# A change to a kernel

A Trainium2 kernel in Tile. Each change is traced through the code before it is run; then its result is given, and at the end why.

## The inputs

From the reference program:

~~~python
D_MODEL = 1024
BATCH = 1
SEQ = 256
DEPTH = 1
RET_HEADS = 4
RET_V_DIM = D_MODEL // 2 // RET_HEADS
RET_QK_DIM = RET_V_DIM // 2
RET_CHUNK = 128
ATT_HEAD_DIM = 64
ATT_HEADS = D_MODEL // 2 // ATT_HEAD_DIM
DILATED_CONFIGS = ((128, 1), (512, 4), (2048, 16))
N_EXPERTS = 16
EC_CAPACITY_FACTOR = 2
D_FF_EXPERT = 2048
RET_QK_W = RET_HEADS * RET_QK_DIM
RET_V_W = RET_HEADS * RET_V_DIM
ATT_W = ATT_HEADS * ATT_HEAD_DIM
MIX_WIDTH = RET_V_W + ATT_W
IN_PROJ_WIDTH = 2 * RET_QK_W + 2 * RET_V_W + 3 * ATT_W
RMS_EPS = 1e-6
GN_EPS = 1e-5
MASK_VALUE = -1e30
DEPTH_2 = 2
POOL_GROUPS = 4
POOL_GROUP_DIM = 128
POOL_WIDTH = POOL_GROUPS * POOL_GROUP_DIM
POOL_WINDOWS = (2, 4, 8, 16)
LRU_HEADS = 10
LRU_HEAD_DIM = 128
LRU_WIDTH = LRU_HEADS * LRU_HEAD_DIM
CONV_WIDTH = 4
LRU_C = 8.0
D_FF = 2816
EPS = 1e-6
IN_WIDTH = POOL_WIDTH + 2 * LRU_WIDTH + 2 * D_MODEL
_drawn_inputs = setup_inputs
def setup_inputs(seed=0):
    out = dict(first_inputs(seed))
    for name, value in second_inputs(seed + 1).items():
        if name != "x":
            out[name + "_2"] = value
    return out
def setup_inputs(seed=0):
    import zlib
    import numpy as np
    out = dict(_drawn_inputs(seed))
    spreads = {}
    factors = {'g_pre_mix': 3.035,
     'g_post_ffn': 8.0,
     'norm_ffn1_2': 5.054,
     'norm_mix_2': 3.944,
     'pool_b_2': 51.052,
     'conv_b_2': 3.479,
     'lru_b_a_2': 49.927,
     'lru_b_x_2': 38.147,
     'norm_ffn2_2': 5.966,
     'final_norm_2': 8.734}
    for name, (base, spread) in spreads.items():
        noise = np.random.default_rng([zlib.crc32(name.encode()), seed]).standard_normal(out[name].shape)
        drawn = base * np.exp(spread * noise) if base else spread * noise
        out[name] = __import__('jax').numpy.asarray(drawn.astype(out[name].dtype))
    for name, factor in factors.items():
        out[name] = (out[name] * factor).astype(out[name].dtype)
    return out
~~~

## The kernel

This version passes the check below. Parts that the changes do not touch are left out, as marked.

~~~python
import math
from contextlib import ExitStack
import concourse.bass as bass
import concourse.tile as tile
from concourse import mybir
from concourse.masks import make_identity
F32 = mybir.dt.float32
F32R = mybir.dt.float32r
I32 = mybir.dt.int32
AF = mybir.ActivationFunctionType
OP = mybir.AluOpType
AX = mybir.AxisListType
PSUM = bass.MemoryType.PSUM
P = 128
D = 1024
KT = 8
S = 256
RA, RB = 4, 4
RATE = 0.5
PM = 4
# ... lines 21 to 23 left out
def half(n):
    return slice(n * 512, (n + 1) * 512)
def tok(t):
    return slice(t * P, (t + 1) * P)
class K:
    def __init__(s, ctx, tc):
        s.ctx, s.tc, s.nc = ctx, tc, tc.nc
        s.cp = ctx.enter_context(tc.tile_pool(name="const", bufs=1))
# ... lines 32 to 38 stand in the diff
        s.mhalf = s.cp.tile([P, 1], F32, name="mhalf")
        s.nc.vector.memset(s.mhalf, -0.5)
    def unit(s, view, t=None):
        if t is None:
            t = s.ring.tile([P, 2048], F32, tag="w", name="w")
        if len(view.shape) == 4:
            t = t.rearrange("p (a b c) -> p a b c", a=view.shape[1], b=view.shape[2])
        elif len(view.shape) == 3:
            a, b = view.shape[1:]
            t = t[:, : a * b].rearrange("p (a b) -> p a b", a=a)
        else:
            t = t[:, : view.shape[1]]
        for i in range(view.shape[1]) if len(view.shape) == 4 else (slice(None),):
            s.udma = s.nc.sync.dma_start(t[:, i], view[:, i])
        if s.front:
            s.queue(s.udma, s.front)
            s.front = None
        return t
    def block(s, view):
        s.nblock += 1
        sh = view.shape
        if s.nblock % 3 == 0 and s.nblock < 18 or s.nblock > 18:
            h = sh[1] // 2
            return [s.unit(view[:, i * h:(i + 1) * h]) for i in range(2)]
        t = s.ringb.tile([P, 4096], F32, tag="w", name="w")
        if len(sh) == 3:
            t = t.rearrange("p (a b) -> p a b", a=sh[1])
        s.udma = s.nc.sync.dma_start(t, view)
# ... lines 67 to 77 stand in the diff
        t = s.wp.tile([P, 2, n], F32R, tag="w", name="hl")
        if len(shape) == 3:
            t = t.rearrange("p i (a b) -> p i a b", a=shape[1])
        a = s.nc.scalar.activation(t[:, 0], src, AF.Copy)
        b = (eng or s.nc.vector).tensor_tensor(t[:, 1], src, t[:, 0].bitcast(F32), OP.subtract)
        if s.after:
            for i, j in zip((a, b), s.after):
                s.queue(i, j)
        s.parts = (a, b)
        return t[:, 0], t[:, 1]
    def queue(s, ins, behind):
        s.tc.add_manual_dep(ins.ins, behind.ins.name, mybir.DependencyInfo(mybir.DependencyClass.NoSync, mybir.DependencyReason.DATA))
    def mm3(s, out, st, mv, start, stop):
# ... lines 91 to 94 left out
        if s.behind:
            s.queue(a, s.behind)
    def bank(s, tag, shape=(512,)):
        return s.ps.tile([P, *shape], F32, tag=tag, name=tag, bufs=4 if tag == "acc" else 2)
    def accs(s):
        return [[s.bank("acc") for n in range(2)] for t in range(2)]
    def tokmm(s, acc, st, w, first, last, ts=(0, 1), ns=(0, 1)):
        for n in ns:
            for t in ts:
                s.mm3(acc[t][n], (st[0][:, tok(t)], st[1][:, tok(t)]), (w[0][:, half(n)], w[1][:, half(n)]), first, last)
    def finish(s, acc, t, pairs, a, b):
# ... lines 106 to 136 left out
        V = s.nc.vector
# ... lines 138 to 148 left out
    def load_rows(s, group, eng):
        rows = s.pd.tile([P, P], F32, tag="rows", name="rows", bufs=2)
        r = 0
        for _, v in group:
            yield rows, eng.dma_start(rows[r:r + v.shape[0], :], v)
            r += v.shape[0]
    def cols(s, group, rows, name):
        nc = s.nc
        res = {}
        n = sum(v.shape[0] for _, v in group)
        pt = s.bank("tr")
        nc.tensor.transpose(pt[:, :n], rows[:n, :], s.ident[:n, :n])
# ... lines 161 to 163 left out
        for k, v in group:
            res[k] = c[:, r:r + v.shape[0]]
            r += v.shape[0]
        res["all"] = c
        return res
    def consts(s):
        nc = s.nc
        V = nc.vector
        N = 2 * S
        di = s.tmp(I32)
        nc.gpsimd.iota(di.rearrange("p (t j) -> p t j", t=2), pattern=[[-P, 2], [1, S]], base=0, channel_multiplier=-1)
        d = s.tmp()
        V.tensor_copy(d, di)
        r12 = s.pe.tile([P, 2048], F32, tag="yg", name="r12")[:, :2 * N].rearrange("p (a n) -> p a n", a=2)
        dl = s.pa.tile([P, 2, N], F32, tag="dl", name="dl")
        s.r1, s.r2, s.dist, s.lnn = r12[:, 0, :], r12[:, 1, :], dl[:, 0, :], dl[:, 1, :]
# ... lines 180 to 185 stand in the diff
            mi = s.tmp(I32)
            V.tensor_scalar(mi, di, b, None, OP.bitwise_and)
            mf = s.tmp()
            V.tensor_copy(mf, mi)
            V.scalar_tensor_tensor(n, mf, 0.0, n, OP.is_equal, OP.add)
        V.tensor_scalar(s.lnn, n, 0.0, -1e30, OP.is_equal, OP.mult)
        for c in (2.0, 3.0):
            q = s.tmp()
            V.tensor_scalar(q, n, c, math.log(c), OP.is_equal, OP.mult)
            V.tensor_tensor(s.lnn, s.lnn, q, OP.add)
    def tmp(s, dt=F32):
        return s.pd.tile([P, 512], dt, tag="tmp", name="tmp", bufs=6)
    def ada(s, I, i, u):
        return s.block(I["w_ada"][0, u * 512:(u + 1) * 512, i * D:(i + 1) * D].rearrange("(a p) n -> p a n", p=P))
    def mod_bank(s, I, i):
        pt = s.bank("up")
        for u in range(2):
            w = s.ada(I, i, u)
            for a in range(4):
                for n in range(2):
                    r = 32 * (2 * (a % 2) + n)
                    k = 4 * u + a
                    s.nc.tensor.matmul(pt[r:r + 32, :], s.cb[:, k, :], w[a // 2][:, a % 2, half(n)], start=k < 2, stop=k > 5)
        m = s.tmp()
        s.nc.vector.tensor_copy(m, pt)
        return m
    def mod_cols(s, I, i):
        V = s.nc.vector
        m = s.mod_bank(I, i)
        tp = s.bank("tr", (4, P))
        for j in range(4):
            s.nc.tensor.transpose(tp[:, j, :], m[:, tok(j)], s.ident)
        mc = s.sm.tile([P, 2, 4], F32, tag="mc", name="mc", bufs=4)
        v = tp.rearrange("p j (a n r) -> p a n j r", a=2, n=2)[:, :, :, :, 0]
        V.tensor_tensor(mc, s.bada[:, 8 * i:8 * i + 8].rearrange("p (n j) -> p n j", n=2), v[:, 0], OP.add)
        V.tensor_tensor(mc, mc, v[:, 1], OP.add)
        return mc.rearrange("p n j -> p (n j)")
    def pieces(s, src):
        sh = list(src.shape)
        if len(sh) == 3:
            m = 512 // sh[2]
            vs = [src[:, i:i + m, :] for i in range(0, sh[1], m)]
        else:
            vs = [src[:, i:i + 512] for i in range(0, sh[1], 512)]
        res = []
        for v in vs:
            t = s.wp.tile([P, 2, 512], F32R, tag="w", name="hl")
            if len(sh) == 3:
                t = t.rearrange("p i (a b) -> p i a b", a=v.shape[1])
            s.nc.scalar.activation(t[:, 0], v, AF.Copy)
            s.npiece += 1
            eng = s.nc.gpsimd if s.npiece % PM == 0 else s.nc.vector
# ... lines 238 to 266 stand in the diff
        xn = s.pa.tile([P, D], F32, tag="xn", name="xn", bufs=2)
        ss = s.sm.tile([P, 3], F32, tag="ss", name="ss")[:, :2]
        for n in range(2):
            nc.scalar.activation(xn[:, half(n)], x[:, t, half(n)], AF.Square, accum_out=ss[:, n:n + 1])
        y, q = s.rstd(ss, D, 1e-6)
        for n in range(2):
            nc.vector.tensor_scalar(xn[:, half(n)], x[:, t, half(n)], y, q, OP.mult, OP.mult)
        return xn
    def residual(s, t, x, src, g, y):
        nc = s.nc
        p = s.pa.tile([P, D], F32, tag="xn", name="p", bufs=2)
        for n in range(2):
            nc.vector.tensor_tensor(p[:, half(n)], src[n], g[:, half(n)], OP.mult)
        for n in range(2):
            nc.vector.scalar_tensor_tensor(x[:, t, half(n)], p[:, half(n)], y, x[:, t, half(n)], OP.mult, OP.add)
    def rms(s, src, out=None, behind=None):
        ss = s.sm.tile([P, 3], F32, tag="ss", name="ss")[:, :len(src)]
        junk = s.tmp()
        for n, i in enumerate(src):
            s.nc.scalar.activation(junk[:, :i.shape[1]], i, AF.Square, accum_out=ss[:, n:n + 1])
        y, q = s.rstd(ss, D, 1e-6, behind)
        out = y if out is None else out
        s.nc.vector.tensor_tensor(out, y, q, OP.mult)
        return out
    def first(s, I, mid):
        nc, tc = s.nc, s.tc
        V, A, G, T = nc.vector, nc.scalar, nc.gpsimd, nc.tensor
        pa, pd, pe, sm = s.pa, s.pd, s.pe, s.sm
        x = s.cp.tile([P, 2, D], F32, name="x")
        rows = s.rows
        for t in range(2):
            nc.sync.dma_start(x[:, t, :], I["x"][0, tok(t), :])
        group = [(n, rows(I[n])) for n in ("c", "g_pre_mix", "g_pre_ffn", "b_ada")]
        c0 = s.cols(group, [r for r, _ in s.load_rows(group, A)][0], "cols0")
        s.bada = c0["b_ada"]
        lg = sm.tile([P, 8], F32, name="lg", bufs=1)
        for i, n in enumerate(("ret_decay_fwd", "ret_decay_bwd")):
            A.dma_start(lg[:, 4 * i:4 * i + 4], s.bcast(I[n], 4))
        wr = sm.tile([P, KT, 16], F32, name="wr", bufs=1)
        A.dma_start(wr.rearrange("p (q r) e -> p q (r e)", r=4), I["w_router"][0].rearrange("(q p r) e -> p q (r e)", p=P, r=4))
        sc = s.sc = sm.tile([P, KT], F32, name="sc", bufs=1)
        A.activation(sc, c0["c"], AF.Silu)
        s.cb = sm.tile([P, KT, 32], F32, name="cb", bufs=1, tag="cb")
# ... lines 310 to 315 stand in the diff
        for hf in range(4):
            for r in range(4):
                T.matmul(pt[32 * hf:32 * hf + 32, r, :], fourth[:, r, :], v[:, hf, :], start=True, stop=True)
        fcol = sm.tile([P, 4, 14], F32, name="fcol", bufs=1)
        V.tensor_copy(fcol, pt)
        s.fcol = fcol.rearrange("p r k -> p k r")
        xn = [s.norm_rows(t, x) for t in range(2)]
        xT = []
        for k in range(0, KT, 2):
            pt = s.bank("acc", (2, S))
            for j in range(2):
                for t in range(2):
                    T.transpose(pt[:, j, tok(t)], xn[t][:, tok(k + j)], s.ident)
            xT.append(pt)
        sc_m = s.mod_cols(I, 1)
        am = sm.tile([P, KT], F32, name="am", bufs=1)
        V.scalar_tensor_tensor(am, sc_m, 1.0, c0["g_pre_mix"], OP.add, OP.mult)
        NH = S + 2
        hx = [pd.tile([P, KT * NH], F32R, tag=n, name=n) for n in ("hh", "hl")]
        h = [i.rearrange("p (k n) -> p k n", k=KT) for i in hx]
        for k in range(KT):
            src = xT[k // 2][:, k % 2, :]
            A.activation(h[0][:, k, :S], src, AF.Identity, scale=am[:, k:k + 1])
            V.scalar_tensor_tensor(h[1][:, k, :S], src, am[:, k:k + 1], h[0][:, k, :S].bitcast(F32), OP.mult, OP.subtract)
        t4 = lambda tag, sh: pa.tile([P, *sh], F32, tag=tag, name=tag)
        aq, ak, av = t4("aq", (4, S)), t4("ak", (4, S)), t4("av", (2, 512))
        rqk, rv, rg = t4("rqk", (4, S)), t4("rv", (2, 512)), t4("rg", (4, S))
        wv = I["w_in"][0].rearrange("(k p) f -> p k f", p=P)
        wide = lambda c: s.block(wv[:, :, c * 512:(c + 1) * 512])
        us = {}
        def chan(c, j, n):
# ... lines 347 to 350 left out
            for q in range(2):
                w, = s.pieces(us[c // 2][q][:, :, o:o + P])
                for k in range(4):
                    kk = 4 * q + k
                    s.mm3(pt, (w[0][:, k, :], w[1][:, k, :]), (h[0][:, kk, :n], h[1][:, kk, :n]), kk == 0, kk == KT - 1)
            return pt
        us = {c: wide(c) for c in (5, 3, 4)}
        pts = [s.bank("up") for t in range(2)]
        for q in range(2):
            for i, w in enumerate(s.pieces(us[5][q])):
                k = 4 * q + i
                for t in range(2):
                    s.mm3(pts[t], (h[0][:, k, tok(t)], h[1][:, k, tok(t)]), (w[0][:, 0, :], w[1][:, 0, :]), k == 0, k == KT - 1)
        for t in range(2):
            A.activation(av[:, t, :], pts[t], AF.Copy)
        for c, dst in ((6, aq), (8, ak)):
            for j in range(2):
                A.activation(dst[:, j, :], chan(c, j, S), AF.Copy)
        s.consts()
        a, e, z, z2, p, q = [sm.tile([P, 8], F32, name=f"lt{i}", bufs=1) for i in range(6)]
        V.tensor_scalar(a, lg, -1.0, None, OP.mult)
        V.tensor_tensor(a, a, lg, OP.min)
        A.activation(e, a, AF.Exp)
        s.log1p(p, e, z, z2, q)
        V.scalar_tensor_tensor(lg, lg, 0.0, p, OP.min, OP.subtract)
        dk = pe.tile([P, 2048], F32, tag="dk", name="dk").rearrange("p (h n) -> p h n", h=4)
        for hd in range(4):
            V.tensor_scalar(dk[:, hd, :], s.r1, lg[:, hd:hd + 1], None, OP.mult)
# ... lines 379 to 385 stand in the diff
        def shift(c):
            pt = s.bank("tr", (S,))
            for k in range(KT):
                for n in range(2):
                    r = 32 * (2 * (k % 2) + n)
                    o = (c[n] % 2) * S
                    T.matmul(pt[r:r + 32, :], shb[:, k, :], us[c[n] // 2][k // 4][:, k % 4, o:o + S], start=k < 2, stop=k > 5)
            m = s.tmp()[:, :S]
            V.tensor_copy(m, pt)
            tp = s.bank("tr", (2, P))
            for j in range(2):
                T.transpose(tp[:, j, :], m[:, tok(j)], s.ident)
            b = sm.tile([P, 2, 2], F32, tag="shc", name="shc", bufs=2)
            v = tp.rearrange("p j (a n r) -> p a n j r", a=2, n=2)[:, :, :, :, 0]
# ... lines 400 to 403 left out
        for n, dst in enumerate((aq, ak)):
            for j in range(2):
                V.tensor_scalar(dst[:, j, :], dst[:, j, :], bq[:, n, j:j + 1], None, OP.add)
        bv = shift((10, 11)).rearrange("p n j -> p (n j)")
        ya = pa.tile([P, 4, S], F32, tag="ya", name="ya")
        att = {}
        def att_a(p):
            pts = [s.bank("acc") for i in range(2)]
            for t in range(2):
                for i in range(2):
                    r = slice(64 * i, 64 * i + 64)
# ... lines 415 to 432 left out
        def att_b(p):
            for i in range(2):
                w = att[p][i]
                tp = s.bank("tr", (2, S))
# ... lines 437 to 461 left out
        def ret_v(hd, v):
            tp = s.bank("tr", (2, P))
# ... lines 464 to 466 left out
        def ret_b(hd):
            py = s.bank("acc", (2, P))
            pr = prs[hd].rearrange("p (s t) -> p s t", s=2)
            for t in range(2):
                for st in range(2):
                    T.matmul(py[:, t, :], pr[:, st, tok(t)], rv[:, st, tok(hd)], start=st == 0, stop=st == 1)
# ... lines 473 to 476 left out
            A.activation(ysb[:, :, tok(hd)], py, AF.Copy)
        v8, y8, q8 = [sm.tile([P, 8], F32, name=n, bufs=1) for n in ("v8", "y8", "q8")]
        def ret_n(hd):
            c = slice(2 * hd, 2 * hd + 4)
            V.tensor_scalar(v8[:, c], mv[:, c, 1], 1e-5, None, OP.add)
            G.tensor_tensor(y8[:, c], v8[:, c], s.mhalf.to_broadcast([P, 4]), OP.pow)
# ... lines 483 to 486 left out
            for d in (hd, hd + 1):
                for t in range(2):
                    o = ysb[:, t, tok(d)]
                    i = 2 * d + t
                    V.tensor_scalar(o, o, mv[:, i, 0:1], y8[:, i:i + 1], OP.subtract, OP.mult)
        def ret_y(hd):
            pt = s.bank("tr")[:, :S]
            for t in range(2):
                T.transpose(pt[:, tok(t)], ysb[:, t, tok(hd)], s.ident)
            f = rg[:, hd, :]
            V.tensor_tensor(f, pt, f, OP.mult)
            A.activation(y[0][:, hd, :], f, AF.Copy)
            V.tensor_tensor(y[1][:, hd, :], f, y[0][:, hd, :].bitcast(F32), OP.subtract)
# ... lines 500 to 513 stand in the diff
                5: [(att_a, 3), (att_c, 1)], 6: [(att_b, 2)], 7: [(att_c, 2)], 8: [(att_b, 3), (ret_a, 0)], 9: [(att_c, 3), (ret_a, 1)],
                10: [(ret_v, 0), (ret_v, 1)], 11: [(ret_b, 0)], 12: [(ret_v, 2), (ret_v, 3), (ret_b, 1)],
                13: [(ret_b, 2), (ret_n, 0)], 14: [(ret_b, 3)], 15: [(ret_n, 2)]}
        att_a(0)
        for n, c in enumerate((7, 9, 0, 1, 2, 3, 4, 5)):
            for j in range(2):
                i = 2 * n + j
                pt = chan(c, j, NH)
                sca = 0.125 if c == 1 else 1.0
                b = sm.tile([P, 1], F32, tag="bcol", name="bcol", bufs=4)
                A.activation(b, pt[:, S:S + 1], AF.Copy, scale=sca)
                if c in (2, 3):
                    rvt[2 * (c - 2) + j] = dst = s.tmp()[:, :S]
                else:
                    dst = {7: aq[:, 2 + j, :], 9: ak[:, 2 + j, :], 0: rqk[:, j, :], 1: rqk[:, 2 + j, :],
                           4: rg[:, j, :], 5: rg[:, 2 + j, :]}[c]
                A.activation(dst, pt[:, :S], AF.Silu if c in (4, 5) else AF.Identity, bias=b, scale=sca)
# ... lines 531 to 533 left out
                if i == 5:
                    gm = yg[:, D:]
                    nc.sync.dma_start(gm, s.bcast(I["g_post_mix"], D))
                    s.mod_sum_rows(accm[2], gm)
                if i == 9:
                    bf = s.mod_sum_cols(3, accm[3])
                if i == 13:
                    sc_f = s.mod_sum_cols(4, accm[4])
                    af = sm.tile([P, KT], F32, name="af", bufs=1)
                    V.scalar_tensor_tensor(af.rearrange("p (q r) -> p q r", r=4), sc_f, 1.0, s.fcol[:, :2, :], OP.add, OP.mult)
                    bf = bf.rearrange("p q r -> p (q r)")
# ... lines 545 to 550 left out
        for c in (1, 0):
            wu[2 * c], wu[2 * c + 1] = s.block(I["w_out"][0, c * 512:(c + 1) * 512, :].rearrange("(j p) n -> p j n", p=P))
        y = [pd.tile([P, KT * NH], F32R, tag=n, name="y" + n)[:, :KT * S].rearrange("p (k n) -> p k n", k=KT) for n in ("hh", "hl")]
        acc = s.accs()
        def mmo(k, ws, first, last, ts=(0, 1)):
            for n in range(2):
                for t in ts:
                    s.mm3(acc[t][n], (y[0][:, k, tok(t)], y[1][:, k, tok(t)]), ws[n], first, last)
        for c in (2, 3):
            for j in range(2):
                k = 2 * c + j
                A.activation(y[0][:, k, :], ya[:, k - 4, :], AF.Copy)
                G.tensor_tensor(y[1][:, k, :], ya[:, k - 4, :], y[0][:, k, :].bitcast(F32), OP.subtract)
# ... lines 564 to 566 left out
        pt = s.bank("up", (16,))
        wrs = sm.tile([P, 16], F32, name="wrs", bufs=1)
        V.tensor_reduce(wrs, wr.rearrange("p k e -> p e k"), AX.X, OP.add)
        T.matmul(pt, one, wrs, start=True, stop=True)
# ... lines 571 to 573 left out
        G.iota(io, pattern=[[1, 32]], base=1, channel_multiplier=0)
        iof = sm.tile([P, 1, 32], F32, name="iof", bufs=1)
        V.tensor_copy(iof[:, 0, :], io)
        ne = 16
        ones = s.tmp()[:ne, :S]
        V.memset(ones, 1.0)
        ret_y(3)
# ... lines 581 to 600 stand in the diff
        def logits(t):
            xT = [s.tmp().rearrange("p (j t) -> p j t", j=4) for hf in range(2)]
            for hf in range(2):
                pt = s.bank("acc", (4, P))
                for j in range(4):
                    T.transpose(pt[:, j, :], s.quads(x[:, t, :], 4 * hf + j), s.ident)
                if hf:
                    V.tensor_copy(xT[hf], pt)
                else:
                    A.activation(xT[hf], pt, AF.Copy)
            pl = s.bank("up", (ne,))
            for k in range(KT):
                T.matmul(pl, xT[k // 4][:, k % 4, :], awr[:, k, :], start=k == 0, stop=k == KT - 1)
            y2[t] = s.rms([x[:, t, half(n)] for n in range(2)])
            V.scalar_tensor_tensor(lt[:, t, :], pl, y2[t], bwr, OP.mult, OP.add)
            V.tensor_reduce(mx[:, t:t + 1], lt[:, t, :], AX.X, OP.max, negate=True)
# ... lines 617 to 703 stand in the diff
            y = s.rms([i for i, _ in src], yx[:, t:t + 1], s.pin)
            for n, (i, o) in enumerate(src):
                a = V.tensor_tensor(i, i, s.gf[:, o], OP.mult)
                if s.pin and n:
                    s.queue(a, s.pin)
            def add():
                for i in range(2):
                    o = x[:, t, half(i)]
                    s.pin = V.scalar_tensor_tensor(o, bank[i], y, o, OP.mult, OP.add)
                    if t:
                        s.queue(s.pin, s.xs)
            return add
        return x, end
# ... lines 717 to 731 stand in the diff
            for q in range(2):
# ... lines 733 to 738 stand in the diff
                        k = 4 * q + r
                        xk = xe[k // 2][:, k % 2, ec] if e else x0[:, k, :]
                        for g in range(4):
                            col = u[2 * r + g // 2].rearrange("p (c a j) -> p a c j", a=2, j=4)[:, g % 2]
                            T.matmul(gu[i][32 * g:32 * g + 32, :], xk, col, start=k == 0, stop=k == KT - 1)
            h = s.tmp()
            A.activation(h, gu[0], AF.Silu)
            if e == 1:
                steps = later()
                ye, s.gf = next(steps)
            elif e == 2:
                next(steps)
            elif e:
                mid()
            if e:
                for t in range(2):
                    fin(t)
            V.tensor_tensor(h, h, gu[1], OP.mult)
            pt = s.bank("tr", (4, P))
            hj = h.rearrange("p (c j) -> p j c", j=4)
            for j in range(4):
# ... lines 760 to 765 stand in the diff
                    for n in range(2):
                        T.matmul(py[t][n], s.ident, ye[t][:, half(n)], start=True, stop=False)
# ... lines 768 to 791 stand in the diff
                res = [([], py[t]) for t in range(2)]
                for t in range(2):
                    for n in range(2):
                        r = slice(64 * n, 64 * n + 64)
                        T.matmul(py[t][n], gT[r, tok(t)], pr[r, :], start=False, stop=True)
                        res[t][0].append((py[t][n], half(n)))
            def fin(t, e=e, gT=gT, pr=pr):
                for n in range(2):
                    pt = s.bank("tr")
                    r = slice(64 * n, 64 * n + 64)
                    T.matmul(pt, gT[r, tok(t)], pr[r, :], start=True, stop=True)
                    if e == 0:
                        V.tensor_copy(ye[t][:, half(n)], pt)
                    else:
                        V.tensor_tensor(ye[t][:, half(n)], ye[t][:, half(n)], pt, OP.add)
        return res
    def open2(s):
        ctx, tc = s.ctx, s.tc
        s.wp = ctx.enter_context(tc.tile_pool(name="wp", bufs=9, reuse_waits="tile"))
        s.sm = ctx.enter_context(tc.tile_pool(name="small", bufs=3, reuse_waits="tile"))
        s.hp = ctx.enter_context(tc.tile_pool(name="hp", bufs=1, reuse_waits="tile"))
        s.mp = ctx.enter_context(tc.tile_pool(name="mp", bufs=1, reuse_waits="tile"))
    def work(s, tag, shape=(S,), dt=F32):
        bufs = {"a": 10, "e": 10, "v": 4, "th": 2, "uc": 5, "gw": 4, "t": 1, "ug": 1, "gs": 2, "vs": 2}[tag]
        return s.mp.tile([P, *shape], dt, tag=tag, name=tag, bufs=bufs)
    def hilo(s, src):
        hi, lo = s.work("a", dt=F32R), s.work("e", dt=F32R)
        s.hi = s.nc.scalar.activation(hi, src, AF.Copy)
        s.nc.vector.tensor_tensor(lo, src, hi.bitcast(F32), OP.subtract)
# ... lines 821 to 823 left out
    def norm(s, t, x, upd, g, xn=None, both=False):
        nc = s.nc
        if xn is None:
            xn = s.hp.tile([P, D], F32, tag="xn", name="xn", bufs=1)
# ... lines 828 to 845 left out
    def cols_h(s, t, n, xn, h, behind=None):
        nc = s.nc
        pt = s.bank("tr", (4, P))
# ... lines 849 to 855 left out
    def boundary(s, x, end, upd, stage):
# ... lines 857 to 862 left out
        xn = s.norm(0, x, upd, g)
# ... lines 864 to 881 left out
        pt = s.bank("up", (2, S))
        stage.head(0, pt, 0, 14)
        xn = s.norm(1, x, upd, g)
# ... lines 885 to 887 left out
        stage.after = s.cols_h(1, 1, xn, h, s.mm)
# ... lines 889 to 891 left out
        pt = s.bank("up", (2, S))
# ... lines 893 to 913 left out
        V = nc.vector
# ... lines 915 to 925 left out
class FFN:
# ... lines 927 to 937 left out
        self.us, self.w0 = self.units(0), [[], []]
# ... lines 939 to 958 left out
        pt = s.bank("tr", (2, P))
# ... lines 960 to 965 left out
    def up(self, c):
        s, nc = self.s, self.s.nc
        us = self.units(c)
# ... lines 969 to 986 left out
        self.acc = s.accs()
# ... lines 988 to 1003 left out
class Mixer:
# ... lines 1005 to 1012 left out
        s, V = self.s, self.s.nc.vector
        self.h = h
        self.w0 = [self.gw(c) for c in range(2)]
# ... lines 1016 to 1032 left out
    def proj(self, u, j, eng=None):
        pt = self.s.bank("up")[:, :S]
        self.s.chanmm(pt, self.s.split(u[:, :, tok(j)], eng), self.h)
        return pt
    def pool_tile(self, u, j, gi):
        s = self.s
        V, A, G = s.nc.vector, s.nc.scalar, s.nc.gpsimd
        W = 2 << gi
        pt = self.proj(u, j)
        up = s.work("uc", (16 + S,))
# ... lines 1043 to 1045 left out
        for b in range(gi + 1):
            nx = s.work("uc", (16 + S,))
            sh = 1 << b
# ... lines 1049 to 1058 left out
        V, po = s.nc.vector, self.po[gi]
# ... lines 1060 to 1065 left out
        pt = self.proj(u, j)
# ... lines 1067 to 1069 left out
    def conv(self, hd):
        s = self.s
        V, A = s.nc.vector, s.nc.scalar
# ... lines 1073 to 1080 left out
        for src, o, eng in ((g, gs, s.nc.gpsimd), (v, vs, V)):
# ... lines 1082 to 1084 left out
    def gates(self, hd):
        s = self.s
        V, A = s.nc.vector, s.nc.scalar
# ... lines 1088 to 1098 left out
        self.exp = A.activation(aa, th[:, 0, :], AF.Exp, scale=col(self.l4), bias=col(self.l4))
# ... lines 1100 to 1117 left out
        pt = s.bank("up", (2, S))
# ... lines 1119 to 1125 left out
    def run(self):
        s, nc, H = self.s, self.s.nc, self.H
        V, A, G = nc.vector, nc.scalar, nc.gpsimd
# ... lines 1129 to 1148 left out
        s.after = None
        for c in range(5):
# ... lines 1151 to 1171 left out
            if c == 0:
                acc = s.accs()
# ... lines 1174 to 1204 left out
        acc = s.accs()
# ... lines 1206 to 1227 left out
        def turn(c):
            tp = s.bank("tr", (2, S))
# ... lines 1230 to 1253 left out
def launch(tc, I, out):
    nc = tc.nc
    with ExitStack() as ctx:
# ... lines 1257 to 1264 left out
        with ExitStack() as c1:
            s.c1, s.c0 = c1, ExitStack()
            s.pd = c1.enter_context(tc.tile_pool(name="pd", bufs=1))
            s.sm = c1.enter_context(tc.tile_pool(name="small1", bufs=4))
            s.pa = c1.enter_context(tc.tile_pool(name="pa", bufs=1))
            s.ringb = s.c0.enter_context(tc.tile_pool(name="ringb", bufs=RB))
            s.pe = s.c0.enter_context(tc.tile_pool(name="pe", bufs=1))
            s.wp = s.c0.enter_context(tc.tile_pool(name="wpa", bufs=4))
# ... lines 1273 to 1289 left out
            mid = lambda: next(step, None)
# ... lines 1291 to 1335 left out
~~~

## The check

Each version is built for the chip and then run in the instruction-level simulator with its race detector on. The run must end, and the outputs must be finite and agree with the reference within bounds. A version can fail by a data race, a semaphore race, a deadlock, NaN or inf, wrong values, a read of memory that it has not written, or a refusal by the build. The simulator fills memory that was never written with NaN and refuses most reads of bytes that still belong to an earlier tile. Tile gives a tile its slot at its first write; tiles of one tag take their slots in the order in which the code first writes them, while other ready work may be reordered; a deadlock over slots is found when the kernel is built.

## Change 1, to the kernel above

~~~diff
--- before.py
+++ after.py
@@ -32,7 +32,7 @@
         s.ring = ctx.enter_context(tc.tile_pool(name="ring", bufs=RA))
         s.ringb = None
         s.after = s.behind = s.front = s.pin = None
-        s.nblock = s.npiece = 0
+        s.nblock = s.npiece = s.nx = 0
         s.ps = ctx.enter_context(tc.tile_pool(name="ps", bufs=2, space=PSUM))
         s.ident = s.cp.tile([P, P], F32, name="ident")
         make_identity(tc.nc, s.ident)
@@ -67,11 +67,12 @@
         h = sh[1] // 2
         return [t[:, :h], t[:, h:]]
     def xblock(s, v, cut=1):
-        t = s.ringx.tile([P, 8192], F32, tag="w", name="w")
-        m = 8192 // cut
+        s.nx += 1
+        t = (s.ringx if s.nx % 3 else s.ringy).tile([P, 8192], F32, tag="w", name="w")[:, :v.shape[1]]
+        m = v.shape[1] // cut
         for i in range(cut):
             s.udma = s.nc.sync.dma_start(t[:, i * m:(i + 1) * m], v[:, i * m:(i + 1) * m])
-        return [t[:, i:i + 1024] for i in range(0, 8192, 1024)]
+        return [t[:, i:i + 1024] for i in range(0, v.shape[1], 1024)]
     def split(s, src, eng=None):
         shape = list(src.shape)
         n = math.prod(shape[1:])
@@ -180,6 +181,8 @@
         V.tensor_scalar(s.r1, d, 0.0, None, OP.max)
         V.tensor_scalar(s.r2, d, -1.0, 0.0, OP.mult, OP.max)
         V.tensor_tensor(s.dist, s.r1, s.r2, OP.add)
+        s.early = s.sm.tile([P, P], F32, name="early", bufs=1)
+        V.tensor_scalar(s.early, s.r2[:, :P], 0.0, None, OP.is_gt)
         n = s.tmp()
         V.tensor_scalar(n, s.dist, 64.0, None, OP.is_le)
         for b in (3, 15):
@@ -238,29 +241,35 @@
             eng.tensor_tensor(t[:, 1], v, t[:, 0].bitcast(F32), OP.subtract)
             res.append((t[:, 0], t[:, 1]))
         return res
-    def mod_row(s, I, i, acc, eng):
-        s.nc.gpsimd.memset(acc, 0.0)
-        eng.dma_start(acc[0:1, :], I["b_ada"][0:1, i * D:(i + 1) * D])
-    def mod_unit(s, w, u, acc, first):
-        for a in range(2):
-            c = s.sc[:, 2 * u + a:2 * u + a + 1]
-            if first and u + a == 0:
-                s.nc.vector.tensor_scalar(acc, w[:, a, :], c, None, OP.mult)
-            else:
-                s.nc.vector.scalar_tensor_tensor(acc, w[:, a, :], c, acc, OP.mult, OP.add)
-    def mod_sum_cols(s, i, acc):
-        pt = s.bank("acc", (KT, 2))
-        for k in range(KT):
-            s.nc.tensor.matmul(pt[:, k, :], s.quads(acc, k), s.one[:, :2], start=True, stop=True)
+    def mod_half(s, w, u, m, bias=None):
+        V = s.nc.vector
+        pt = s.bank("up")
+        for a in range(4):
+            for n in range(2):
+                r = 32 * (2 * (a % 2) + n)
+                s.nc.tensor.matmul(pt[r:r + 32, :], s.cb[:, 4 * u + a, :], w[a // 2][:, a % 2, half(n)], start=a < 2, stop=a > 1)
+        if u:
+            V.tensor_tensor(m, pt, m, OP.add)
+        elif bias is not None:
+            V.tensor_tensor(m, pt, bias, OP.add)
+        else:
+            V.tensor_copy(m, pt)
+    def mod_sum_cols(s, i, m):
+        V = s.nc.vector
+        tp = s.bank("tr", (4, P))
+        for r in range(4):
+            s.nc.tensor.transpose(tp[:, r, :], m.rearrange("p (c r) -> p r c", r=4)[:, r, :], s.ident)
         mc = s.sm.tile([P, 2, 4], F32, tag="mc", name="mc", bufs=4)
-        s.nc.vector.tensor_tensor(mc, s.fcol[:, 2 + 2 * i:4 + 2 * i, :], pt.rearrange("p (q r) o -> p q r o", r=4)[:, :, :, 0], OP.add)
+        v = tp.rearrange("p j (a n r) -> p a n j r", a=2, n=2)[:, :, :, :, 0]
+        V.tensor_tensor(mc, s.fcol[:, 2 + 2 * i:4 + 2 * i, :], v[:, 0], OP.add)
+        V.tensor_tensor(mc, mc, v[:, 1], OP.add)
         return mc
     def quads(s, ap, k):
         return ap.rearrange("p (q c r) -> p q r c", r=4, c=P)[:, k // 4, k % 4, :]
-    def mod_sum_rows(s, acc, out):
+    def mod_sum_rows(s, m, out):
         for n in range(2):
             pt = s.bank("acc")
-            s.nc.tensor.matmul(pt, s.one, acc[:, half(n)], start=True, stop=True)
+            s.nc.tensor.matmul(pt, s.sel[:, n, :], m, start=True, stop=True)
             s.nc.vector.tensor_tensor(out[:, half(n)], pt, out[:, half(n)], OP.mult)
     def norm_rows(s, t, x):
         nc = s.nc
@@ -310,6 +319,14 @@
         V.tensor_copy(s.cb, sc[:, :, None].to_broadcast([P, KT, 32]))
         one = s.one = sm.tile([P, P], F32, name="one", bufs=1)
         V.memset(one, 1.0)
+        s.sel = sm.tile([P, 2, P], F32, name="sel", bufs=1)
+        nc.gpsimd.memset(s.sel, 0.0)
+        for r in range(4):
+            nc.gpsimd.memset(s.sel[32 * r:32 * r + 1, r % 2, :], 1.0)
+        bias2 = sm.tile([P, 512], F32, name="bias2", bufs=1)
+        nc.gpsimd.memset(bias2, 0.0)
+        for n in range(2):
+            A.dma_start(bias2[32 * n:32 * n + 1, :], I["b_ada"][0:1, 2 * D + 512 * n:2 * D + 512 * n + 512])
         pt = s.bank("tr", (4, 14))
         v = c0["all"][:, 16:72].rearrange("p (k h) -> p h k", h=4)
         fourth = s.ident.rearrange("p (c r) -> p r c", r=4)
@@ -379,7 +396,7 @@
             V.scalar_tensor_tensor(dk[:, hd, :], s.r2, lg[:, 4 + hd:5 + hd], dk[:, hd, :], OP.mult, OP.add)
             A.activation(dk[:, hd, :], dk[:, hd, :], AF.Exp)
         sh_m = s.mod_cols(I, 0)
-        shb = sm.tile([P, KT, 32], F32, name="shb", bufs=1, tag="cb")
+        shb = sm.tile([P, KT, 32], F32, name="shb", bufs=1)
         V.tensor_copy(shb, sh_m[:, :, None].to_broadcast([P, KT, 32]))
         A.activation(h[0][:, :, S:], sh_m[:, :, None].to_broadcast([P, KT, 2]), AF.Copy)
         V.tensor_tensor(h[1][:, :, S:], sh_m[:, :, None].to_broadcast([P, KT, 2]), h[0][:, :, S:].bitcast(F32), OP.subtract)
@@ -500,14 +517,13 @@
         gm = af = bf = awr = bwr = None
         accm = {}
         def mod_step(i):
-            j, u = 2 + i // 4, i % 4
-            if u == 0:
-                accm[j] = t4("av", (D,)) if j == 5 else pa.tile([P, D], F32, tag="xn", name="macc", bufs=2)
-                if j == 2:
-                    s.mod_row(I, j, accm[j], A)
-            if u % 2 == 0:
-                accm["w"] = s.ada(I, j, u // 2)
-            s.mod_unit(accm["w"][u % 2], u, accm[j], j > 2)
+            j, u = 2 + i // 4, i % 4 // 2
+            if i % 4 == 0:
+                accm[j] = t4("av", (512,)) if j == 5 else pa.tile([P, 512], F32, tag="xn", name="m", bufs=2)
+            if i % 2 == 0:
+                accm["w"] = s.ada(I, j, u)
+            else:
+                s.mod_half(accm["w"], u, accm[j], bias2 if j == 2 else None)
         rvt = {}
         bias = lambda pt, sc: (lambda b: A.activation(b, pt[:, S:S + 1], AF.Copy, scale=sc))
         side = {0: [], 1: [(att_a, 1)], 2: [(att_b, 0)], 3: [(att_a, 2), (att_c, 0)], 4: [(att_b, 1)],
@@ -581,20 +597,28 @@
         for k in range(2):
             mmo(k, s.pieces(wu[0][:, k, :]), False, False)
         ws = [s.pieces(wu[1][:, k, :]) for k in range(2)]
-        ex0 = []
-        def extra(*tiles):
+        w0 = {}
+        s.last0 = None
+        def next_dma():
+            if s.last0:
+                s.queue(s.udma, s.last0)
+            s.last0 = s.udma
+        def extra(v, o, *tiles):
+            us = []
             for pool, tag, m, n in tiles:
-                u = pool.tile([P, m], F32, tag=tag, name="wx", bufs=n)
-                o = sum(i.shape[1] for i in ex0)
-                s.udma = nc.sync.dma_start(u, s.rows_x(I, "w_down_e", 0, 0)[:, o:o + m])
-                ex0.append(u)
+                u = pool.tile([P, m if m != 2048 else KT * NH], F32, tag=tag, name="wx", bufs=n)[:, :m]
+                s.udma = nc.sync.dma_start(u, v[:, o:o + m])
+                next_dma()
+                o += m
+                us.append(u)
+            return us
         t1 = lambda tag: (pa, tag, 1024, 1)
-        extra(*[t1(i) for i in ("aq", "ak", "rqk", "rv")])
+        rows0 = lambda n, b: s.rows_x(I, n, 0, b)
+        up1 = extra(rows0("w_up_e", 1), 4096, *[t1(i) for i in ("aq", "ak", "rqk")])
         lt = sm.tile([P, 2, ne], F32, name="lt", bufs=1)
         aff = sm.tile([P, 2, ne], F32, name="aff", bufs=1)
         mx = sm.tile([P, 2], F32, tag="mx", name="mx")
         ssum = sm.tile([P, 2], F32, tag="sme", name="sme")
-        pa_t = s.bank("tr")
         y2 = [None, None]
         def to_x(t):
             s.residual(t, x, acc[t], gm, s.rms(acc[t]))
@@ -617,87 +641,119 @@
             s.exp = A.activation(aff[:, t, :], lt[:, t, :], AF.Exp, bias=mx[:, t:t + 1], accum_out=ssum[:, t:t + 1])
             V.reciprocal(ssum[:, t:t + 1], ssum[:, t:t + 1])
             V.tensor_scalar(aff[:, t, :], aff[:, t, :], ssum[:, t:t + 1], None, OP.mult)
-            T.transpose(pa_t[:ne, tok(t)], aff[:, t, :], s.ident)
         for t in range(2):
             for k in range(2):
                 mmo(2 + k, ws[k], False, k == 1, (t,))
             to_x(t)
         s.c0.close()
-        s.ringx = s.c1.enter_context(s.tc.tile_pool(name="ringx", bufs=3, reuse_waits="tile"))
-        w0 = [s.xblock(s.rows_x(I, n, 0, 0)) for n in ("w_gate_e", "w_up_e")]
+        s.ringx = s.c1.enter_context(s.tc.tile_pool(name="ringx", bufs=2, reuse_waits="tile"))
+        s.ringy = s.c1.enter_context(s.tc.tile_pool(name="ringy", bufs=1, reuse_waits="tile"))
+        for n in ("w_gate_e", "w_up_e"):
+            w0[n, 0] = s.xblock(rows0(n, 0))
+            next_dma()
+        up1 += extra(rows0("w_up_e", 1), 7168, t1("rv"))
+        v = rows0("w_gate_e", 1)
+        us = []
+        for j in range(0, 8192, 2048):
+            us.append(s.unit(v[:, j:j + 2048]))
+            next_dma()
+        w0["w_gate_e", 1] = us
+        dn1 = extra(rows0("w_down_e", 1), 0, t1("ya"))
+        w0["w_up_e", 1] = extra(rows0("w_up_e", 1), 0, (pd, "hh", 2048, 1), (pd, "hl", 2048, 1)) + up1
+        w0["w_down_e", 0] = s.xblock(rows0("w_down_e", 0))
+        next_dma()
+        xn2, tmp2 = (pa, "xn", 1024, 2), (pd, "tmp", 512, 6)
+        dn1 += extra(rows0("w_down_e", 1), 1024, xn2, xn2, tmp2, tmp2)
         for t in range(2):
             logits(t)
-        flat = lambda i: pd.tile([P, KT * NH], F32R, tag=i, name="x" + i)[:, :2 * D].rearrange("p (t d) -> p t d", t=2)
-        xh, xl = flat("hh"), flat("hl")
-        xs = [pa.tile([P, D], F32, tag="xn", name="xs", bufs=2) for t in range(2)]
-        for n in range(2):
-            for t in range(2):
-                o = half(n)
-                s.queue(A.activation(xs[t][:, o], x[:, t, o], AF.Identity, scale=y2[t]), s.exp)
-                A.activation(xh[:, t, o], xs[t][:, o], AF.Copy)
-                G.tensor_tensor(xl[:, t, o], xs[t][:, o], xh[:, t, o].bitcast(F32), OP.subtract)
-        at = pa_t[:ne, :S]
-        wk = s.tmp()[:ne, :S]
-        m8 = sm.tile([P, 8], F32, tag="m8", name="m8", bufs=1)[:ne]
-        for i in range(4):
-            V.max(m8, wk if i else at)
-            V.match_replace(wk, m8, wk if i else at, -1.0)
-        V.tensor_scalar(wk, wk, -1.0, None, OP.is_equal)
-        ce = s.tmp()[:ne, :S]
-        V.tensor_tensor_scan(ce, ones, wk, 0.0, OP.mult, OP.add)
-        V.tensor_tensor(ce, ce, wk, OP.mult)
-        pt = s.bank("tr")
+        bc = s.bank("tr")[:, :S]
         for t in range(2):
-            T.transpose(pt[:, t * ne:(t + 1) * ne], ce[:, t * P:(t + 1) * P], s.ident[:ne, :ne])
-        pos = pt[:, :2 * ne].rearrange("p (t e o) -> p t e o", t=2, o=1)
+            T.matmul(bc[:, tok(t)], aff[:, t, 0:1].to_broadcast([P, P]), s.ident, start=True, stop=True)
+        cnt = sm.tile([P, 2, 3], F32, name="cnt", bufs=1)
+        rank = sm.tile([P, 2], F32, name="rank", bufs=1)
+        junk = s.tmp()
+        sl0 = sm.tile([P, 2, 32], F32, name="sl0", bufs=1)
+        gts0 = sm.tile([P, 2, 32], F32, name="gts0", bufs=1)
+        x0 = sm.tile([P, KT, 32], F32, name="x0", bufs=1, tag="shb")
+        for t in range(2):
+            a0 = aff[:, t, 0:1]
+            jk = lambda i: junk[:, i * P:(i + 1) * P]
+            V.scalar_tensor_tensor(jk(0), bc[:, tok(t)], a0, s.early, OP.is_equal, OP.mult, accum_out=cnt[:, t, 0:1])
+            for i in range(2):
+                V.scalar_tensor_tensor(jk(1 + i), bc[:, tok(i)], a0, one, OP.is_ge if t > i else OP.is_gt, OP.mult, accum_out=cnt[:, t, 1 + i:2 + i])
+        V.tensor_tensor(rank, cnt[:, :, 0], cnt[:, :, 1], OP.add)
+        V.scalar_tensor_tensor(rank, rank, 1.0, cnt[:, :, 2], OP.add, OP.add)
+        for t in range(2):
+            V.tensor_scalar(sl0[:, t], iof[:, 0], rank[:, t:t + 1], y2[t], OP.is_equal, OP.mult)
+        for t in range(2):
+            V.tensor_scalar(gts0[:, t], iof[:, 0], rank[:, t:t + 1], aff[:, t, 0:1], OP.is_equal, OP.mult)
         gts = pa.tile([P, 2, ne, 32], F32, tag="rg", name="gts")
         sall = pa.tile([P, 2, ne, 32], F32R, tag="dl", name="sall")
-        x0 = sm.tile([P, KT, 32], F32, name="x0", bufs=1, tag="cb")
-        for e in (slice(0, 1), slice(1, ne)):
+        xe, xs, ces = [], [], []
+        def gather0(k):
+            pt = s.bank("tr")[:, :32]
             for t in range(2):
-                sh = [P, e.stop - e.start, 32]
-                V.tensor_tensor(sall[:, t, e], pos[:, t, e].to_broadcast(sh), iof.to_broadcast(sh), OP.is_equal)
-        for t in range(2):
-            G.tensor_tensor(gts[:, t], sall[:, t].bitcast(F32), aff[:, t, :, None].to_broadcast([P, ne, 32]), OP.mult)
-        xe = []
-        def gather(k, n, pt, dst):
+                T.matmul(pt, s.quads(x[:, t, :], k), sl0[:, t], start=t == 0, stop=t == 1)
+            A.activation(x0[:, k, :], pt, AF.Identity, scale=af[:, k:k + 1], bias=bf[:, k:k + 1])
+        def choose():
+            at = s.bank("acc")[:ne, :S]
             for t in range(2):
-                sl = sall[:, t, :n].rearrange("p e c -> p (e c)")
-                T.matmul(pt, s.quads(xh[:, t, :], k), sl, start=t == 0, stop=False)
-                T.matmul(pt, s.quads(xl[:, t, :], k), sl, start=False, stop=t == 1)
-            s.xev = V.tensor_scalar(dst, pt, af[:, k:k + 1], bf[:, k:k + 1], OP.mult, OP.add)
-        def gather0(k):
-            gather(k, 1, s.bank("tr")[:, :32], x0[:, k, :])
+                T.transpose(at[:, tok(t)], aff[:, t, :], s.ident)
+            wk = s.tmp()[:ne, :S]
+            m8 = sm.tile([P, 8], F32, tag="m8", name="m8", bufs=1)[:ne]
+            for i in range(4):
+                V.max(m8, wk if i else at)
+                V.match_replace(wk, m8, wk if i else at, -1.0)
+            V.tensor_scalar(wk, wk, -1.0, None, OP.is_equal)
+            ce = s.tmp()[:ne, :S]
+            V.tensor_tensor_scan(ce, ones, wk, 0.0, OP.mult, OP.add)
+            V.tensor_tensor(ce, ce, wk, OP.mult)
+            ces.append(ce)
+        def spread():
+            pt = s.bank("tr")
+            for t in range(2):
+                T.transpose(pt[:, t * ne:(t + 1) * ne], ces[0][:, t * P:(t + 1) * P], s.ident[:ne, :ne])
+            pos = pt[:, :2 * ne].rearrange("p (t e o) -> p t e o", t=2, o=1)
+            flat = lambda i: pd.tile([P, KT * NH], F32R, tag=i, name="x" + i)[:, :2 * D].rearrange("p (t d) -> p t d", t=2)
+            xs.extend(flat(i) for i in ("hh", "hl"))
+            sh = [P, ne, 32]
+            for t in range(2):
+                V.tensor_tensor(sall[:, t], pos[:, t].to_broadcast(sh), iof.to_broadcast(sh), OP.is_equal)
+                G.tensor_tensor(gts[:, t], sall[:, t].bitcast(F32), aff[:, t, :, None].to_broadcast(sh), OP.mult)
+            for n in range(2):
+                for t in range(2):
+                    o = half(n)
+                    A.activation(xs[0][:, t, o], x[:, t, o], AF.Identity, scale=y2[t])
+                    V.scalar_tensor_tensor(xs[1][:, t, o], x[:, t, o], y2[t], xs[0][:, t, o].bitcast(F32), OP.mult, OP.subtract)
         def gathers(k):
             if not xe:
                 xe.extend(t4(n, (2, 512)) for n in ("aq", "ak", "rqk", "rv"))
-            gather(k, ne, s.bank("acc"), xe[k // 2][:, k % 2, :])
+            pt = s.bank("acc")
+            for t in range(2):
+                sl = sall[:, t].rearrange("p e c -> p (e c)")
+                for i in range(2):
+                    T.matmul(pt, s.quads(xs[i][:, t, :], k), sl, start=t + i == 0, stop=t + i == 2)
+            V.tensor_scalar(xe[k // 2][:, k % 2, :], pt, af[:, k:k + 1], bf[:, k:k + 1], OP.mult, OP.add)
         def later():
             row = pa.tile([P, D], F32, tag="xn", name="row", bufs=2)
             s.queue(nc.sync.dma_start(row[0:1, :], I["b_ada"][0:1, 5 * D:]), s.udma)
             s.queue(nc.sync.dma_start(row[32:33, :], I["g_post_ffn"]), s.udma)
             gf = t4("ya", (D,))
-            yield [flat(n)[:, t, :].bitcast(F32) for t, n in enumerate(("hh", "hl"))], gf
+            yield [pd.tile([P, KT * NH], F32, tag=n, name="y" + n)[:, :D] for n in ("hh", "hl")], gf
             for n in range(2):
                 pt = s.bank("tr")
                 T.matmul(pt, one[32:33, :], row[32:33, half(n)], start=True, stop=True)
                 V.tensor_copy(gf[:, half(n)], pt)
                 pt = s.bank("tr")
-                T.matmul(pt, one, accm[5][:, half(n)], start=True, stop=False)
+                T.matmul(pt, s.sel[:, n, :], accm[5], start=True, stop=False)
                 T.matmul(pt, one[0:1, :], row[0:1, half(n)], start=False, stop=True)
                 V.tensor_tensor(gf[:, half(n)], pt, gf[:, half(n)], OP.mult)
             yield
         def first_expert(w, b):
-            if w == "w_down_e" and b == 0:
-                extra(t1("ya"), *[(pa, "xn", 1024, 2)] * 2, *[(pd, "tmp", 512, 6)] * 2)
-                return [u[:, i:i + 512] for u in ex0 for i in range(0, u.shape[1], 512)]
-            if b == 0:
-                return w0[w == "w_up_e"]
-            v = s.rows_x(I, w, 0, b)
-            if w == "w_gate_e":
-                return [u[:, i:i + 1024] for u in [s.unit(v[:, j:j + 2048]) for j in range(0, 8192, 2048)] for i in (0, 1024)]
-            return s.xblock(v)
-        ye = s.experts(I, x0, xe, gts, gather0, gathers, later, mid, first_expert)
+            if (w, b) in w0:
+                return w0[w, b]
+            return dn1 + s.xblock(rows0(w, b)[:, 4096:])
+        ye = s.experts(I, x0, xe, gts, gts0, gather0, gathers, choose, spread, later, mid, first_expert)
         yx = s.cp.tile([P, 2], F32, name="yx")
         def end(t):
             src, bank = ye[t]
@@ -717,15 +773,15 @@
     def rows_x(s, I, w, e, b):
         n = 1024 if w == "w_down_e" else 512
         return I[w][0, e, n * b:n * b + n, :].rearrange("(p r) f -> p (r f)", p=P)
-    def experts(s, I, x0, xe, gts, gather0, gathers, later, mid, first_expert):
+    def experts(s, I, x0, xe, gts, gts0, gather0, gathers, choose, spread, later, mid, first_expert):
         nc = s.nc
         V, A, T = nc.vector, nc.scalar, nc.tensor
         pa = s.pa
         NE = gts.shape[2]
         def load(w, e, b):
-            if e == 0:
-                return first_expert(w, b)
-            return s.xblock(s.rows_x(I, w, e, b), 4 if e == NE - 1 and w == "w_down_e" and b else 1)
+            us = first_expert(w, b) if e == 0 else s.xblock(s.rows_x(I, w, e, b), 4 if e == NE - 1 and w == "w_down_e" and b else 1)
+            m = 512 if w == "w_down_e" else 1024
+            return [u[:, i:i + m] for u in us for i in range(0, u.shape[1], m)]
         for e in range(NE):
             ec = slice(e * 32, e * 32 + 32)
             gu = [s.bank("acc") for _ in range(2)]
@@ -733,6 +789,8 @@
                 if e == 0:
                     for k in range(4 * q, 4 * q + 4):
                         gather0(k)
+                    if q:
+                        choose()
                 for i, w in enumerate(("w_gate_e", "w_up_e")):
                     u = load(w, e, q)
                     for r in range(4):
@@ -760,6 +818,8 @@
                 T.transpose(pt[:, j, :], hj[:, j, :], s.ident)
             ht = s.tmp().rearrange("p (j c) -> p j c", j=4)
             A.activation(ht, pt, AF.Copy)
+            if e == 0:
+                spread()
             if e == NE - 1:
                 py = s.accs()
                 for t in range(2):
@@ -768,24 +828,21 @@
             pt = s.bank("tr")
             for t in range(2):
                 gr = s.sm.tile([P, 4, 32], F32, tag="gr", name="gr", bufs=2)
-                a = V.tensor_copy(gr, gts[:, t, e:e + 1, :].to_broadcast([P, 4, 32]))
-                if e == 0:
-                    s.queue(a, s.xev)
+                V.tensor_copy(gr, (gts[:, t, e:e + 1, :] if e else gts0[:, t:t + 1, :]).to_broadcast([P, 4, 32]))
                 T.transpose(pt[:, tok(t)], gr.rearrange("p a b -> p (a b)"), s.ident)
             gT = s.sm.tile([P, S], F32, tag="gT", name="gT", bufs=2)
             A.activation(gT, pt[:, :S], AF.Copy)
             dn = s.bank("up")
             for b in range(2):
                 u = load("w_down_e", e, b)
-                w = [i[:, n:n + 512] for i in u for n in (0, 512)] if u[0].shape[1] == 1024 else u
                 for j in range(8):
                     g = 2 * b + j // 4
                     for n in range(2):
                         r = 64 * n + 32 * (j % 2)
-                        T.matmul(dn[r:r + 32, :], ht[:, j % 4, 32 * g:32 * g + 32], w[2 * j + n], start=b == 0 and j < 2, stop=b == 1 and j > 5)
-                if e + b == 0:
-                    for k in range(KT):
-                        gathers(k)
+                        T.matmul(dn[r:r + 32, :], ht[:, j % 4, 32 * g:32 * g + 32], u[2 * j + n], start=b == 0 and j < 2, stop=b == 1 and j > 5)
+            if e == 0:
+                for k in range(KT):
+                    gathers(k)
             pr = pa.tile([P, 512], F32, tag="xn", name="pr", bufs=2)
             V.tensor_copy(pr, dn)
             if e == NE - 1:
~~~

### Trace

1. Hunks in order.
 - `s.nx` counter.
 - `xblock`: rings `ringx`/`ringy`, width taken from `v`.
 - `consts`: new `s.early` from `r2`.
 - `mod_half` on an "up" bank replaces `mod_row`/`mod_unit`; `mod_sum_cols` uses a "tr" bank; `mod_sum_rows` uses `s.sel`.
 - New tiles `sel`, `bias2`; `shb` leaves tag "cb".
 - `mod_step` rewritten over `xn` and `av`.
 - `extra`/`next_dma`: expert 0 weights in aq, ak, rqk, rv, ya, hh, hl, xn, tmp.
 - `pa_t` removed; ringx 2 plus ringy 1.
 - Expert 0 ranked by counts (`bc`, `cnt`, `rank`, `sl0`, `gts0`); `choose`, `spread`, `gathers` moved later.
 - `later`, `first_expert`, `load` and the `experts` signature.

2. `mod_half`. For a = 0..3, n = 0,1, r = 32*(2*(a%2)+n). a=0 gives quadrants 0 and 1, a=1 gives 2 and 3, both with start; a=2,3 return to them with stop. Each quadrant gets one start and then one accumulate. The Trainium skill's PSUM page says first_mm clears bits per bank and written quadrant, so the four open groups do not clear one another. With u=0, `m` is written; with u=1, `V.tensor_tensor(m, pt, m, OP.add)` adds. Only one input is in PSUM. The weight index `w[a // 2][:, a % 2, half(n)]` is that of `mod_bank`.

3. Selection rows. `sel[32*r, r % 2, :]` = 1: n=0 takes rows 0 and 64, n=1 takes 32 and 96. Those are exactly the quadrants 2*(a%2)+n. `bias2` puts b_ada chunk n of modulation 2 at row 32*n, inside quadrant n and counted once; other rows are memset to zero first. The row sum is right.

4. `mod_sum_cols`. The transpose of columns 4c+r gives tp[c, r, row]. The view `p a n j r` at r=0 reads rows 64a+32n; v[:,0] and v[:,1] are [P,2,4] in (n, j), which matches `fcol`'s (q, r) since channel = 512q+4c+r. tp is 512 fp32, one bank. Each add has one PSUM input.

5. `mod_step` trips. i=0: tile for j=2 and load u=0; i=1 multiplies and writes; i=2 loads; i=3 adds. `mod_sum_rows(accm[2])` is at i=5. j=3 is first written at i=5 and read at 9; j=4 is written at i=9, when j=2 is free; j=5 takes `av` at i=13, after `(att_c, 3)` at 9. The call itself is in left-out lines, as before. Does `cb` survive until i=15? `shb` now has its own tag and nothing else writes tag "cb". `x0` takes tag "shb" after the last `shift`.

6. Weight layout. up b=1: hh 0–2047, hl 2048–4095, aq 4096, ak 5120, rqk 6144, rv 7168: 8192 in all, list in order. down b=1: ya 0, xn 1024, xn 2048, tmp 3072, tmp 3584, then the block at 4096. gate b=1 is four ring units. `load` cuts to 1024 for gate and up (8 pieces) and 512 for down (16 pieces), used as `u[2*j+n]`. nx: gate0=1 ringx, up0=2 ringx, down0=3 ringy, down b=1 is 4 and reuses gate0's slot, whose last reader is q=0.

7. Could the forced DMA order close a cycle? The chain is aq, ak, rqk, gate0, up0, rv, units, ya, hh, hl, down0, xn, xn, tmp, tmp. Each waits on readers already issued: attention, `mmo`, `residual`. None depends on a later DMA of the chain. `ye` and `xs` on hh/hl come after the q=1 matmuls and the gathers respectively; `xe` on aq..rv comes after q=1; `pr` on xn comes after down b=1.

8. tmp has 6 slots. Held: `ones` and two weight tiles. `logits` needs two xT and one junk at a time: 6. In `choose`: ones, two weights, wk, ce and perhaps rank junk: 6. After `choose`: two weights, ce, h, ht: 5. `ones` is held until the scan writes `ce` and the two weights until the matmuls that read `ht`, both later tmp tiles, and by these counts each finds a slot within the six.

9. PSUM. "acc": gu holds two, `at` a third. `gathers` runs after gu is consumed. "tr": bc is done before gather0; `spread`'s pt follows ht's copy. "up": in the expert loop dn only. Within 4, 2, 2.

10. Ranking. iota gives d = j − p for the first 128 columns, so r2 > 0 where j < p: `early` marks earlier tokens of the tile. bc[m, n] = aff[n, t, 0], a product with ones and zeros. For t=0 both counts use is_gt; for t=1, i=0 uses is_ge, i=1 is_gt. Adding in-tile ties and 1 gives ranks 1..256 without repeats. `iof` is 1..32, so ranks above 32 match nothing. The order of slots differs from `ce`, but `sl0` and `gts0` share it and e=0 uses both. The chosen set is the top 32, with ties to the earlier token.
 Does bc come back bit-equal to aff? A small error would let a token count itself in is_gt. The Trainium skill does not say how fp32 products round; one nonzero term times 1.0 is exact in fp32 arithmetic. The accumulate operation of `scalar_tensor_tensor` with mult is likewise taken as a sum; the printed lines do not state it.

11. `gather0`: x columns by `sl0` (carrying y2), then scale af and bias bf: the normed, modulated token. `gathers`: four matmuls, start at t+i=0 once, stop at t+i=2 once. The low part is x*y2 minus the high part. `y2` lives until `spread`; no `rms` call stands between.

12. `later`: accm[5] through `sel` restores both halves; the b_ada row is added at K=1. `ye` tiles are [P, 2064] cut to 1024 columns.

13. Space. Growth is early 512, sel 1024, bias2 2048, shb 1024, sl0 and gts0 512, plus small tiles: about 5.2 KB. ringx plus ringy remain 98304 bytes. Visible large pools: ring 32768, c0's 98304, pd 29824, pa 40960, x and ident 8704: 210560 before the small pool, hp to others left out. A passing total already at or above the 212992 nominal means the allocator's limit is not the nominal one, so the margin cannot be formed.

14. Forecast: no printed line yields a race, a stale read or a slot cycle. The riskiest new access is DMA into hh/hl, xn and tmp ahead of `logits`, closed by the readers being issued before it. The remaining doubts are space, the count accumulation and the exact equality of bc. A pass is expected.

Verdict before the run: it passes the check (chance of passing: 77 in 100).

### Result

The version passed the check. It also gave the right result on a Trainium2 chip.

## Why change 1 passed

A near version deadlocked:

~~~text
DeadlockException: Deadlock detected!
Tile shb_566 (needed by I-567, InstTensorCopy from kernel.py::400) is waiting for a slot of tag 'cb' of pool 'small1' (bufs=1); all of that tag's slots are held by cb_108.
Tile up_1244 (needed by I-1245, InstMatmult from kernel.py::250) is waiting for a slot of tag 'up' (without tag= or offset=, a tile's tag is its name) of pool 'ps' (bufs=2); all of that tag's slots are held by up_1145, up_1209.
Tile w_1419 (needed by I-1420, InstDMACopy from kernel.py::66) is waiting for a slot of tag 'w' (without tag= or offset=, a tile's tag is its name) of pool 'ringb' (bufs=4); all of that tag's slots are held by w_1183, w_1383, w_250, w_252.
[cut]
~~~

From that version to this one:

~~~diff
--- before.py
+++ after.py
@@ -397,5 +397,5 @@
             A.activation(dk[:, hd, :], dk[:, hd, :], AF.Exp)
         sh_m = s.mod_cols(I, 0)
-        shb = sm.tile([P, KT, 32], F32, name="shb", bufs=1, tag="cb")
+        shb = sm.tile([P, KT, 32], F32, name="shb", bufs=1)
         V.tensor_copy(shb, sh_m[:, :, None].to_broadcast([P, KT, 32]))
         A.activation(h[0][:, :, S:], sh_m[:, :, None].to_broadcast([P, KT, 2]), AF.Copy)
@@ -675,5 +675,5 @@
         sl0 = sm.tile([P, 2, 32], F32, name="sl0", bufs=1)
         gts0 = sm.tile([P, 2, 32], F32, name="gts0", bufs=1)
-        x0 = sm.tile([P, KT, 32], F32, name="x0", bufs=1, tag="cb")
+        x0 = sm.tile([P, KT, 32], F32, name="x0", bufs=1, tag="shb")
         for t in range(2):
             a0 = aff[:, t, 0:1]
~~~

The easiest place to break is the lifetime of `s.cb`. `mod_half` makes `s.cb[:, 4 * u + a, :]` an operand of matmuls that `mod_step` issues through the later projection loop. In the kernel before the change those modulations used `s.sc` on Vector. The last reader of `cb` was then `mod_cols(I, 0)`, just before `shb`, so sharing tag "cb" with bufs=1 was safe.

The line that keeps it right is `shb = sm.tile([P, KT, 32], F32, name="shb", bufs=1)`, which gives `shb` its own slot. `x0` then takes tag "shb", whose printed readers, in `shift`, come well before it.

The near version kept tag "cb" on both tiles. Its message says `shb_566` waits for a slot held by `cb_108`. The release of `cb_108` needs the later `mod_half` matmuls. One of them is I-1245, waiting for `up_1244`: by the hunk numbers, line 250 is the matmul in `mod_half`. The readers that would free `up_1145` and `up_1209` likely stand behind the `shb` copy, directly or through the shifts that read `shb`. The message does not name those pairs.

The deciding rule comes from the message and the stated slot rule: a new tile of a full tag waits for the holder's last reader, so that reader must not depend on the new tile. That deadlock was found in the build and gives no program for the chip.

The trace in hindsight. Step 5 decided it: it asked whether `cb` survives to i=15 and closed this with the new tag of `shb` and the tag "shb" of `x0`. One sentence of step 7 is false: it puts `xs` on hh/hl after the gathers, but `spread` writes `xs` before `gathers`, which reads it. `xs` comes after the q=1 matmuls, and `ye` comes after the gathers. The step's conclusion still holds, because the weights in hh/hl are last read by the q=1 matmuls. Recounted: the growth is 512+1024+2048+1024+512 = 5120 bytes plus small tiles, and the listed pools sum to 210560. Step 14 named the early weight DMAs as riskiest, while the run shows the tag mattered most. Step 5 rested on left-out calls of `mod_step`. Step 10 guessed the accumulate operation and the exactness of `bc`. Step 13 could not form the margin. The simulator and chip passes settle for this input that the result is right, and the build settles space.

To carry over. When a change adds later readers to a tile in a one-slot tag, check every later tile of that tag: its first write must not come before those readers in the code if they depend on it.
